# Attention: softmax normaliser folded into the head norm, sample-key reductions moved from DVE to Pool, sample steps rescheduled

A Trainium2 kernel in raw Bass, reviewed for correctness before it was run.

## The reference

~~~python
import math
import jax, jax.numpy as jnp
from jax import lax
import numpy as np
D_MODEL = 1024
BATCH = 1
SEQ = 512
DEPTH = 2
DEC_BATCH = 8
DEC_SEQ = 1
PAST_LEN = 256
PAGE_SIZE = 128
N_A = DEPTH // 2
N_B = DEPTH - N_A
HEAD_DIM = 64
N_HEADS = D_MODEL // (2 * HEAD_DIM)
QK_DIM = N_HEADS * 2 * HEAD_DIM
V_DIM = N_HEADS * 2 * HEAD_DIM
D_FF = ((8 * D_MODEL // 3 + 255) // 256) * 256
CONV_WIDTH = 31
ROPE_THETA = 10000.0
Q_BLOCK = 128
EPS = 1e-6
LAMBDA_STD = 0.1
kernel_name = "yoco_conformer_diffattn_step"
def rms_norm(x, g):
    xf = x.astype(jnp.float32)
    y = xf * lax.rsqrt(jnp.mean(xf * xf, axis=-1, keepdims=True) + EPS)
    return (y * g.astype(jnp.float32)).astype(x.dtype)
def layer_norm(x, g, b):
    xf = x.astype(jnp.float32)
    mu = jnp.mean(xf, axis=-1, keepdims=True)
    xc = xf - mu
    y = xc * lax.rsqrt(jnp.mean(xc * xc, axis=-1, keepdims=True) + EPS)
    return (y * g.astype(jnp.float32) + b.astype(jnp.float32)).astype(x.dtype)
def swiglu_ffn(x, w_in, w_out):
    gate, up = jnp.split(x @ w_in, 2, axis=-1)
    return (jax.nn.silu(gate) * up) @ w_out
def rope(x, pos):
    half = HEAD_DIM // 2
    freqs = ROPE_THETA ** (-jnp.arange(half, dtype=jnp.float32) * 2.0 / HEAD_DIM)
    ang = pos.astype(jnp.float32)[:, None] * freqs[None, :]
    cos = jnp.cos(ang)[None, :, None, None, :]
    sin = jnp.sin(ang)[None, :, None, None, :]
    xf = x.astype(jnp.float32)
    x1, x2 = xf[..., :half], xf[..., half:]
    out = jnp.concatenate([x1 * cos - x2 * sin, x2 * cos + x1 * sin], axis=-1)
    return out.astype(x.dtype)
def conv_module(x_n, prev, w_in, b_in, dw, dw_b, ln_g, ln_b, w_out, b_out):
    a, g = jnp.split(x_n @ w_in + b_in, 2, axis=-1)
    u = a * jax.nn.sigmoid(g)
    full = jnp.concatenate([prev.astype(u.dtype), u], axis=1)
    c = lax.conv_general_dilated(
        full, dw[:, None, :].astype(u.dtype), window_strides=(1,), padding='VALID',
        dimension_numbers=('NWC', 'WIO', 'NWC'), feature_group_count=D_MODEL)
    c = layer_norm(c + dw_b, ln_g, ln_b)
    out = jax.nn.silu(c) @ w_out + b_out
    return out, full[:, -(CONV_WIDTH - 1):]
def diff_attention(q, q_pos, k, v, k_pos, lam):
    b, nq = q.shape[0], q.shape[1]
    blk = Q_BLOCK if nq % Q_BLOCK == 0 else nq
    nb = nq // blk
    qb = q.reshape(b, nb, blk, N_HEADS, 2, HEAD_DIM).transpose(1, 0, 2, 3, 4, 5)
    pb = q_pos.reshape(nb, blk)
    scale = HEAD_DIM ** -0.5
    def one_block(args):
        qi, pi = args
        s = jnp.einsum('bqhcd,bkhcd->bhcqk', qi, k).astype(jnp.float32) * scale
        mask = k_pos[None, :] <= pi[:, None]
        s = jnp.where(mask, s, -jnp.inf)
        p = jax.nn.softmax(s, axis=-1)
        a = p[:, :, 0] - lam * p[:, :, 1]
        return jnp.einsum('bhqk,bkhe->bqhe', a.astype(v.dtype), v)
    o = lax.map(one_block, (qb, pb))
    return o.transpose(1, 0, 2, 3, 4).reshape(b, nq, N_HEADS, 2 * HEAD_DIM)
def setup_inputs(seed: int = 0) -> dict:
    key = jax.random.key(seed)
    ks = jax.random.split(key, 32)
    n_pages = PAST_LEN // PAGE_SIZE
    n_pool = (DEC_BATCH * n_pages * 5) // 4
    f32 = jnp.float32
    nrm = lambda k, shape, s: jax.random.normal(k, shape, f32) * s
    gain = lambda k, shape: 1.0 + 0.02 * jax.random.normal(k, shape, f32)
    page_table = jax.random.permutation(ks[5], n_pool)[:DEC_BATCH * n_pages]
    page_table = page_table.reshape(DEC_BATCH, n_pages).astype(jnp.int32)
    return {
        "x_prompt": nrm(ks[0], (BATCH, SEQ, D_MODEL), 1.0),
        "x_sample": nrm(ks[1], (DEC_BATCH, DEC_SEQ, D_MODEL), 1.0),
        "state_conv": nrm(ks[2], (N_A, DEC_BATCH, CONV_WIDTH - 1, D_MODEL), 0.5),
        "cache_k": nrm(ks[3], (n_pool, PAGE_SIZE, N_HEADS, 2 * HEAD_DIM), 1.0),
        "cache_v": nrm(ks[4], (n_pool, PAGE_SIZE, N_HEADS, 2 * HEAD_DIM), 1.0),
        "page_table": page_table,
        "norm_ffn": gain(ks[6], (DEPTH, 2, D_MODEL)),
        "ffn_w_in": nrm(ks[7], (DEPTH, 2, D_MODEL, 2 * D_FF), D_MODEL ** -0.5),
        "ffn_w_out": nrm(ks[8], (DEPTH, 2, D_FF, D_MODEL), D_FF ** -0.5),
        "norm_mix": gain(ks[9], (DEPTH, D_MODEL)),
        "conv_w_in": nrm(ks[10], (N_A, D_MODEL, 2 * D_MODEL), D_MODEL ** -0.5),
        "conv_b_in": nrm(ks[11], (N_A, 2 * D_MODEL), 0.02),
        "conv_dw": nrm(ks[12], (N_A, CONV_WIDTH, D_MODEL), CONV_WIDTH ** -0.5),
        "conv_dw_b": nrm(ks[13], (N_A, D_MODEL), 0.02),
        "conv_ln_g": gain(ks[14], (N_A, D_MODEL)),
        "conv_ln_b": nrm(ks[15], (N_A, D_MODEL), 0.02),
        "conv_w_out": nrm(ks[16], (N_A, D_MODEL, D_MODEL), D_MODEL ** -0.5),
        "conv_b_out": nrm(ks[17], (N_A, D_MODEL), 0.02),
        "kv_norm": gain(ks[18], (D_MODEL,)),
        "w_kv": nrm(ks[19], (D_MODEL, QK_DIM + V_DIM), D_MODEL ** -0.5),
        "w_q": nrm(ks[20], (N_B, D_MODEL, QK_DIM), D_MODEL ** -0.5),
        "lambda_q1": nrm(ks[21], (N_B, HEAD_DIM), LAMBDA_STD),
        "lambda_k1": nrm(ks[22], (N_B, HEAD_DIM), LAMBDA_STD),
        "lambda_q2": nrm(ks[23], (N_B, HEAD_DIM), LAMBDA_STD),
        "lambda_k2": nrm(ks[24], (N_B, HEAD_DIM), LAMBDA_STD),
        "subln_g": gain(ks[25], (N_B, 2 * HEAD_DIM)),
        "w_o": nrm(ks[26], (N_B, V_DIM, D_MODEL), V_DIM ** -0.5),
        "norm_final": gain(ks[27], (D_MODEL,)),
    }
def reference(x_prompt, x_sample, state_conv, cache_k, cache_v, page_table,
              norm_ffn, ffn_w_in, ffn_w_out, norm_mix,
              conv_w_in, conv_b_in, conv_dw, conv_dw_b, conv_ln_g, conv_ln_b,
              conv_w_out, conv_b_out, kv_norm, w_kv, w_q,
              lambda_q1, lambda_k1, lambda_q2, lambda_k2, subln_g, w_o, norm_final):
    def run(x, pos, conv_prev, past_k, past_v):
        b, s = x.shape[0], x.shape[1]
        conv_states = []
        k_new = v_new = k_all = v_all = k_pos = None
        for l in range(DEPTH):
            if l == N_A:
                kv = rms_norm(x, kv_norm) @ w_kv
                k_new = rope(kv[..., :QK_DIM].reshape(b, s, N_HEADS, 2, HEAD_DIM), pos)
                k_new = k_new.reshape(b, s, N_HEADS, 2 * HEAD_DIM)
                v_new = kv[..., QK_DIM:].reshape(b, s, N_HEADS, 2 * HEAD_DIM)
                if past_k is None:
                    k_all, v_all, k_pos = k_new, v_new, pos
                else:
                    k_all = jnp.concatenate([past_k.astype(k_new.dtype), k_new], axis=1)
                    v_all = jnp.concatenate([past_v.astype(v_new.dtype), v_new], axis=1)
                    k_pos = jnp.arange(k_all.shape[1], dtype=jnp.int32)
                k_all = k_all.reshape(b, -1, N_HEADS, 2, HEAD_DIM)
            x = x + 0.5 * swiglu_ffn(rms_norm(x, norm_ffn[l, 0]), ffn_w_in[l, 0], ffn_w_out[l, 0])
            h = rms_norm(x, norm_mix[l])
            if l < N_A:
                mix, st = conv_module(h, conv_prev[l], conv_w_in[l], conv_b_in[l],
                                      conv_dw[l], conv_dw_b[l], conv_ln_g[l], conv_ln_b[l],
                                      conv_w_out[l], conv_b_out[l])
                conv_states.append(st)
            else:
                j = l - N_A
                lam_init = 0.8 - 0.6 * math.exp(-0.3 * l)
                lam = (jnp.exp(jnp.sum(lambda_q1[j].astype(jnp.float32) * lambda_k1[j].astype(jnp.float32)))
                       - jnp.exp(jnp.sum(lambda_q2[j].astype(jnp.float32) * lambda_k2[j].astype(jnp.float32)))
                       + lam_init)
                q = rope((h @ w_q[j]).reshape(b, s, N_HEADS, 2, HEAD_DIM), pos)
                o = diff_attention(q, pos, k_all, v_all, k_pos, lam)
                o = rms_norm(o, subln_g[j]) * (1.0 - lam_init)
                mix = o.reshape(b, s, V_DIM) @ w_o[j]
            x = x + mix
            x = x + 0.5 * swiglu_ffn(rms_norm(x, norm_ffn[l, 1]), ffn_w_in[l, 1], ffn_w_out[l, 1])
        return rms_norm(x, norm_final), jnp.stack(conv_states, axis=0), k_new, v_new
    pos_p = jnp.arange(x_prompt.shape[1], dtype=jnp.int32)
    prev_p = jnp.zeros((N_A, x_prompt.shape[0], CONV_WIDTH - 1, D_MODEL), x_prompt.dtype)
    y_prompt, conv_p, k_p, v_p = run(x_prompt, pos_p, prev_p, None, None)
    n_dec, past_len = page_table.shape[0], page_table.shape[1] * PAGE_SIZE
    past_k = cache_k[page_table].reshape(n_dec, past_len, N_HEADS, 2 * HEAD_DIM)
    past_v = cache_v[page_table].reshape(n_dec, past_len, N_HEADS, 2 * HEAD_DIM)
    pos_s = past_len + jnp.arange(x_sample.shape[1], dtype=jnp.int32)
    y_sample, conv_s, k_s, v_s = run(x_sample, pos_s, state_conv, past_k, past_v)
    return (y_prompt, y_sample, conv_p, k_p, v_p, conv_s, k_s, v_s)
_drawn_inputs = setup_inputs
def setup_inputs(seed=0):
    import zlib
    import numpy as np
    out = dict(_drawn_inputs(seed))
    spreads = {}
    factors = {'norm_ffn': 3.76,
     'norm_mix': 2.667,
     'conv_b_in': 2.754,
     'conv_ln_g': 3.259,
     'conv_ln_b': 2.867,
     'kv_norm': 2.906,
     'lambda_q1': 4.077,
     'lambda_k1': 6.874,
     'subln_g': 41.346,
     'norm_final': 9.702,
     'conv_b_out': 5.392}
    for name, (base, spread) in spreads.items():
        noise = np.random.default_rng([zlib.crc32(name.encode()), seed]).standard_normal(out[name].shape)
        drawn = base * np.exp(spread * noise) if base else spread * noise
        out[name] = __import__('jax').numpy.asarray(drawn.astype(out[name].dtype))
    for name, factor in factors.items():
        out[name] = (out[name] * factor).astype(out[name].dtype)
    return out
~~~

## The kernel before

This version passed the check below.

Parts that the change does not touch are left out, as marked.

~~~python
import math
from contextlib import ExitStack
import numpy as np
import concourse.bass as bass
from concourse import mybir
from concourse.alu_op_type import AluOpType as ALU
F32 = mybir.dt.float32
F32R = mybir.dt.float32r
BF16 = mybir.dt.bfloat16
I32 = mybir.dt.int32
ACT = mybir.ActivationFunctionType
AX = mybir.AxisListType
P = 128
D = 1024
KD = D // P
SEQ = 512
NS = 8
T = SEQ + NS
HALF = T // 2
FF = 2816
KF = FF // P
HEADS = 8
HD = 64
CW = 31
PAST = 256
PAGE = 128
NPG = PAST // PAGE
NPOOL = NS * NPG * 5 // 4
EPS = 1e-6
SCALE = HD ** -0.5
LAM_INIT = 0.8 - 0.6 * math.exp(-0.3 * 1)
KW = KF // 2
MIX = KF - KD
NEG = -1.0e30
VEC = {}
# ... lines 36 to 40 left out
NVEC = _at
C_ID, C_ROT, C_MASK, C_PAIR, C_EVEN, C_ODD = 0, P, 2 * P, 3 * P, 3 * P + HD, 3 * P + HD + 1
NCST = C_ODD + 1
DVE_TAPS, POOL_TAPS, PE_TAPS = 13, 12, 6
LAST_TAPS = (11, 8, 12)
# ... lines 46 to 81 left out
def trunk(nc, xT, vec_d, cst_d, rope_d, lam_d, stateT, state, cache_k, cache_v, pages, w_in, w_out, c_in, c_out,
          w_kv, w_q, w_o, y_d, conv_d, new_state_d, k_d, v_d, vs_d):
    q_dram = nc.dram_tensor("q_dram", (NS, D), F32, kind="Internal").ap()
    phases = plan(w_in, w_out, c_in, c_out, w_kv, w_q, w_o)
    KIND = {}
# ... lines 87 to 89 left out
    with ExitStack() as ctx:
        def sb(name, shape, dt=F32):
            return ctx.enter_context(nc.sbuf_tensor(name, shape, dt))
        def sem(name):
            return ctx.enter_context(nc.semaphore(name))
        cursor = [-(-nc.sbuf_base // 32) * 32]
        top = cursor[0]
        def place(name, shape, dt=F32, at=None):
            size = int(np.prod(shape[1:])) * (2 if dt == BF16 else 4)
            if at is None:
                at = cursor[0]
                cursor[0] += -(-size // 32) * 32
# ... lines 102 to 116 left out
        t_act = place("t_act", [P, 2, T])
        t_out = place("t_out", [P, 2, T])
        vec = place("vec", [P, NVEC])
        cst = place("cst", [P, NCST])
        ones_d = place("ones_d", [P, P])
        ident_b = place("ident_b", [P, P], BF16)
        mask_b = place("mask_b", [P, P], BF16)
        v_s = place("v_s", [P, HEADS, NS])
        neglam = place("neglam", [P, 1])
        pairco = place("pairco", [P, 1])
        sub_g = place("sub_g", [P, 1])
        lam_s = place("lam_s", [1, 8])
        pages_s = place("pages_s", [1, NS * NPG], I32)
        mx = place("mx", [P, 2, 2])
        nmx = place("nmx", [P, 2, 2])
        lsum = place("lsum", [P, 2, 2])
        rl = place("rl", [P, 2, 2])
        rl2 = place("rl2", [P, 2])
        mx_s = place("mx_s", [P, 4])
        var = place("var", [P, 6])
        inv = place("inv", [P, 6])
        minus_half = place("minus_half", [P, 6])
        assert cursor[0] <= nc.sbuf_usable_end, cursor[0]
        sb("fence", [P, (cursor[0] - top) // 4])
        XG, HH, HL = where["xg_hi"][0], where["h_hi"][0], where["h_lo"][0]
        room = MIX * T * 4
        def over(base, size, items):
            made, at = [], base
            for name, shape in items:
                made.append(place(name, shape, at=at))
                at = where[name][1]
            assert at <= base + size, (items, at - base - size)
# ... lines 149 to 155 left out
        cs_k, v_tok = over(HH, room, [("cs_k", [P, 2, T]), ("v_tok", [P, KD, SEQ])])
        qT, cs_q, pr = over(HL, room, [("qT", [P, KD, T]), ("cs_q", [P, 2, T]), ("pr", [P, 2, 2, SEQ])])
        kT, at_n, aT, s_dec, p_dec, an_dec = over(HH, room, [
            ("kT", [P, KD, T]), ("at_n", [P, 2, SEQ]), ("aT", [P, 2, SEQ]), ("s_dec", [P, NPG, NS, 2 * HEADS]),
            ("p_dec", [P, PAST + 1]), ("an_dec", [P, NS, HEADS])])
        vT, page = over(XG, 2 * KD * T * 4, [("vT", [P, SEQ // P, D]), ("page", [P, 4, D])])
        page_4, = over(where["cs_q"][0], 2 * T * 4, [("page_4", [P, D])])
        tg0 = where["t_gate"][0]
        qb, kprod = over(tg0, 6 * T * 4, [("qb", [P, 2, D]), ("kprod", [P, D])])
        av, = over(XG, SEQ // P * D * 4, [("av", [HD, D])])
        at_dec, own, dec_o, dec_sq, dec_n, z_dec = over(tg0 + D * 4, 2 * D * 4, [("at_dec", [P, NPG, NS, HD + HEADS])] + [
            (n, [P, HD]) for n in ("own", "dec_o", "dec_sq", "dec_n")] + [("z_dec", [P, NS, HEADS, 2])])
        K_SLOTS = [page[:, i, :] for i in range(4)] + [page_4[:, :]]
        V_SLOTS = K_SLOTS + [qb[:, 0, :]]
        ps_all = ctx.enter_context(nc.psum_tensor("ps_all", [P, 8, 512], F32))
# ... lines 171 to 228 left out
        qb_full = [sem(f"qb_full{s}") for s in range(2)]
        v_page_used = sem("v_page_used")
        scores_done = sem("scores_done")
        max_done = sem("max_done")
        exp_done = sem("exp_done")
        a_done = sem("a_done")
        aT_done = sem("aT_done")
        aT_copied = sem("aT_copied")
        o_done = sem("o_done")
        o_squared = sem("o_squared")
        o_stat, o_var, o_inv, o_spread = sem("o_stat"), sem("o_var"), sem("o_inv"), sem("o_spread")
        o_normed = sem("o_normed")
        o_hi_made = sem("o_hi_made")
        o_lo_made = sem("o_lo_made")
        kprod_done = sem("kprod_done")
        kred_done = sem("kred_done")
        d_new, d_scores, d_max, d_exp, d_weights = (sem(n) for n in ("d_new", "d_scores", "d_max", "d_exp", "d_weights"))
        d_turned, d_turned_read, d_out, d_squared, d_stat, d_normed = (
            sem(n) for n in ("d_turned", "d_turned_read", "d_out", "d_squared", "d_stat", "d_normed"))
        d_inv, d_spread = sem("d_inv"), sem("d_spread")
        d_cleared, d_av_copied, d_av_turned = sem("d_cleared"), sem("d_av_copied"), sem("d_av_turned")
        glu_pad = sem("glu_pad")
        win_done = sem("win_done")
        final_done = sem("final_done")
        N_IN = 16 * 4
        N_KV_OUT = 16 * (2 * KD + 1)
        N_OUT = 16 * (KD + 2)
        block = ctx.enter_context(nc.Block())
        def groups(engine, ph, body, first=False, last=False):
            a, b = int(first), ph.groups - int(last)
            if ph.groups <= 2:
# ... lines 260 to 273 left out
        def coming(ph, g, c):
            if c < 2:
                return ph, g, c + 2
            if isinstance(g, int) and g == ph.groups - 1:
                return (ph.next, 0, c - 2) if ph.next else None
            return ph, g + 1, c - 2
        def col(name, i):
            at = VEC[name] + i
            return vec[:, at:at + 1] if isinstance(at, int) else vec[:, bass.ds(at, 1)]
        def at(tensor, m):
            return tensor[:, m, :] if isinstance(m, int) else tensor[:, bass.ds(m, 1), :].rearrange("p a t -> p (a t)")
        def gain(s, k):
            name, i = (("ffn", 0), ("mix", 0), ("ffn", 1), ("kv", 0), ("ffn", 2), ("mix", 1), ("ffn", 3))[s]
            return col(name, KD * i + k)
        SET_AFTER = {("down", 0): 1, ("conv_out", 0): 2, ("down", 1): 3, ("down", 2): 5, ("o", 0): 6, ("down", 3): None}
        SUMS_BEFORE = {("down", 0): KD, ("conv_out", 0): 2 * KD, ("down", 1): 3 * KD, ("down", 2): 4 * KD,
                       ("o", 0): 5 * KD, ("down", 3): 6 * KD}
        MID_HI, MID_GATE, MID_DVE = 4, 7, 7
        Q0 = KIND["q"][0].unit0
        K0 = KIND["k"][0].unit0
        V0 = KIND["v"][0].unit0
        STEPS = HEADS * (SEQ // P)
        SCORES_AT = NS * NPG + 7
        TURN_AT = SCORES_AT + 4
        BLOCKS = tuple(s * HALF + at for s in range(2) for at in (0, P, HALF - P))
        def shares(m):
            return LAST_TAPS if isinstance(m, int) and m == KD - 1 else (DVE_TAPS, POOL_TAPS, PE_TAPS)
        def diagonal(m, i):
            return diag[:, (m + i // PE_TAPS) % 2 if isinstance(m, int) else m, i % PE_TAPS, :]
        def fresh(ph):
            return ph.kind in ("up", "conv_in", "k", "q") and not (ph.kind == "up" and ph.j == 2)
        @block.sync
        def _(sp):
            def load_chunk(ph, g, c):
                n = ph.chunk0 + 4 * g + c
                if not (isinstance(n, int) and n < 4):
                    wait_then_address(sp, weights_ready, n - 3)
                dst = raw[:, c, 0:ph.tiles * P].rearrange("p (k c) -> p k c", c=P)
# ... lines 312 to 315 left out
            def load_page(i):
                if i >= len(K_SLOTS):
                    sp.wait_ge(kprod_done, i - len(K_SLOTS) + 1)
                s = i % len(K_SLOTS)
                sp.dma_start(K_SLOTS[s], page_of(i, cache_k)).then_inc(k_page_full[s], 16)
            def load_q(b):
                if b >= 2:
                    sp.wait_ge(kprod_done, NPG * (b - 1))
                sp.dma_start(qb[:, b % 2, :], q_dram[b:b + 1, :].broadcast_to([P, D])).then_inc(qb_full[b % 2], 16)
            def load_v_page(i):
                if i == 0:
                    sp.wait_ge(kprod_done, NS * NPG)
                if i >= len(V_SLOTS):
                    sp.wait_ge(v_page_used, i - len(V_SLOTS) + 1)
# ... lines 330 to 369 left out
        def _(pe):
            def chunk(ph, g, c, made=None):
                n = ph.chunk0 + 4 * g + c
                u = ph.unit0 + (4 * g + c if ph.per == 1 else 2 * g + c // 2)
# ... lines 374 to 464 left out
            def scores(s):
# ... lines 466 to 476 left out
                mm.then_inc(scores_done, 1)
            def turn_a(s):
                pe.wait_ge(a_done, s + 1)
                if s >= 2:
# ... lines 481 to 513 left out
            def sample_scores():
                pe.wait_ge(o_normed, SCORES_AT // 4)
                pe.wait_ge(kred_done, NS * NPG)
                pe.wait_ge(d_new, 3)
                for g in range(NPG):
                    nc.tensor.transpose(ps_all[:, 7, g * P:(g + 1) * P], s_dec[:, g].rearrange("p b j -> p (b j)"),
                                        cst[:, C_ID:C_ID + P])
                nc.tensor.matmul(ps_all[:, 7, PAST:PAST + 1], z_dec[:, :, :, :].rearrange("p b h c -> p (b h c)"),
                                 ones_d[:, 0:1], start=True, stop=True).then_inc(d_scores, 1)
            def turn_samples():
                pe.wait_ge(o_normed, TURN_AT // 4)
                pe.wait_ge(d_weights, 1)
                for g in range(NPG):
                    nc.tensor.matmul(ps_all[:, 7, g * HD:(g + 1) * HD], p_dec[:, g * P:(g + 1) * P],
                                     cst[:, C_PAIR:C_PAIR + HD], start=True, stop=True)
                nc.tensor.matmul(ps_all[:, 7, 2 * HD:3 * HD], p_dec[:, PAST:PAST + 1].broadcast_to([P, P]),
                                 cst[:, C_PAIR:C_PAIR + HD], start=True, stop=True).then_inc(d_turned, 1)
            def sample_values(i):
                b, g = divmod(i, NPG)
                weights = at_dec[:, g].rearrange("p b c -> p (b c)")[:, b * HD:(b + 1) * HD]
                pe.wait_ge(v_page_full[i % len(V_SLOTS)], 16 * (i // len(V_SLOTS) + 1))
                for c in range(2):
                    mm = nc.tensor.matmul(ps_all[0:HD, 2 + c, :], weights, V_SLOTS[i % len(V_SLOTS)][:, c * SEQ:(c + 1) * SEQ],
                                          start=i == 0, stop=i == NS * NPG - 1)
                mm.then_inc(v_page_used, 1)
            def attention():
                pe.wait_ge(rope_done, 2 * KD)
                turn_q()
                pe.wait_ge(drained, Q0 + KD)
                pe.wait_ge(in_kt, 16)
                pe.wait_ge(const_done, 4)
                scores(0)
                scores(1)
                pe.wait_ge(q_copied, 1)
                for s in range(STEPS + 3):
                    if s + 2 < STEPS:
                        scores(s + 2)
                    if 1 <= s <= STEPS:
                        if s == 1:
                            pe.wait_ge(in_vt, 16)
                        values(s - 1)
                    if s < STEPS:
                        turn_a(s)
                    h, t = divmod(s - 5, 4)
                    if t == 0 and 0 <= h < HEADS:
                        if s == SCORES_AT + 2:
                            pe.wait_ge(d_exp, 1)
                        if s == TURN_AT + 2:
                            pe.wait_ge(d_turned_read, 1)
                        head_stat(h)
                    if t == 1 and 0 <= h < HEADS:
                        head_spread(h)
                    if s == SCORES_AT:
                        sample_scores()
                    if s == TURN_AT:
                        turn_samples()
                    if s >= STEPS:
                        for i in range(*((0, 6), (6, 10), (10, NS * NPG))[s - STEPS]):
                            sample_values(i)
                pe.wait_ge(d_av_copied, 2)
                for h in range(HEADS):
                    mm = nc.tensor.matmul(ps_all[:, 0, h * NS:(h + 1) * NS], av[:, h * P:(h + 1) * P],
                                          cst[0:HD, C_ID + h:C_ID + HD:HEADS], start=True, stop=True)
                mm.then_inc(d_av_turned, 1)
                pe.wait_ge(d_squared, 1)
# ... lines 579 to 634 left out
        def _(act):
# ... lines 636 to 777 left out
                act.wait_ge(chunk_used, ph.chunk0 + ph.chunks)
                for m in range(KD):
                    x_hi(4, m)
                store_v(KD - 1)
                act.wait_ge(vs_copied, KD)
                act.dma_start(vs_d, v_s[:, :, :]).then_inc(kv_out, 16)
            def attention():
                def exps(s):
                    keys = (s % 4 + 1) * P
                    act.wait_ge(max_done, s + 1)
                    if s >= 2:
                        act.wait_ge(a_done, s - 1)
                    for c in range(2):
                        e = nc.scalar.activation(pr[:, s % 2, c, 0:keys], ps_all[:, 2 * (s % 2) + c, 0:keys], ACT.Exp,
                                                 scale=SCALE, bias=nmx[:, s % 2, c:c + 1],
                                                 accum_out=lsum[:, s % 2, c:c + 1])
                    e.then_inc(exp_done, 1)
                act.wait_ge(q_turned, 1)
                nc.scalar.activation(kprod[0:NS, :].rearrange("p (a c) -> p a c", a=2), ps_all[0:NS, 4:6, :], ACT.Copy
                                     ).then_inc(q_copied, 1)
                act.wait_ge(q_copied, 1)
                act.dma_start(q_dram, kprod[0:NS, :]).then_inc(q_stored, 16)
                exps(0)
                for s in range(STEPS + 5):
                    if s + 1 < STEPS:
                        exps(s + 1)
                    if s < STEPS:
                        keys = (s % 4 + 1) * P
                        act.wait_ge(aT_done, s + 1)
                        nc.scalar.activation(aT[:, s % 2, 0:keys], ps_all[:, 4 + s % 2, 0:keys], ACT.Copy
                                             ).then_inc(aT_copied, 1)
                    if s == SCORES_AT + 1:
                        act.wait_ge(d_max, 2)
                        nc.scalar.activation(p_dec[:, :], ps_all[:, 7, 0:PAST + 1], ACT.Exp, scale=SCALE, bias=mx_s[:, 1:2],
                                             accum_out=mx_s[:, 2:3]).then_inc(d_exp, 1)
                    h, t = divmod(s - 8, 4)
                    if t == 0 and 0 <= h < HEADS:
                        act.wait_ge(o_normed, h + 1)
                        nc.scalar.activation(h_hi[:, MIX + h, 0:SEQ], sq[:, 1, 0:SEQ], ACT.Copy, scale=sub_g[:, 0:1]
                                             ).then_inc(o_hi_made, 1)
                    h, t = divmod(s - 4, 4)
                    if t == 0 and 0 <= h < HEADS:
                        act.wait_ge(o_done, h + 1)
                        nc.scalar.activation(acc[:, 0:SEQ], ps_all[:, 6, :], ACT.Copy)
                        nc.scalar.activation(sq[:, 0, 0:SEQ], ps_all[:, 6, :], ACT.Square).then_inc(o_squared, 1)
                act.wait_ge(v_page_used, NS * NPG)
                nc.scalar.activation(av[:, SEQ:D], ps_all[0:HD, 3, :], ACT.Copy).then_inc(d_av_copied, 1)
                act.wait_ge(d_out, 2)
# ... lines 826 to 846 left out
        def _(dve):
            links = [0]
            def link(instruction):
                links[0] += 1
                instruction.then_inc(dve_self, 1)
# ... lines 852 to 867 left out
            def rms(squares=ps_var):
                made[0] += 1
                dve.wait_ge(var_done, made[0])
                nc.vector.tensor_scalar(var[:, :], squares, EPS, None, ALU.add).then_inc(var_read, 1)
                dve.wait_ge(spread_done, made[0])
                nc.vector.tensor_copy(halves(rstd[:, :]), ps_stat).then_inc(rstd_made, 1)
# ... lines 874 to 883 left out
            dve.wait_ge(lam_step, 1)
            nc.vector.tensor_reduce(lam_s[0:1, 0:2], lam_prod[0:1, :, :], AX.X, ALU.add).then_inc(lam_step, 1)
            dve.wait_ge(lam_step, 3)
            nc.vector.tensor_scalar(lam_s[0:1, 4:5], lam_s[0:1, 3:4], lam_s[0:1, 2:3], LAM_INIT, ALU.subtract, ALU.subtract
# ... lines 888 to 907 left out
            def residual(ph):
                s = SET_AFTER[ph.kind, ph.j]
                def body(g):
                    for c in range(4):
# ... lines 912 to 915 left out
                        if last:
                            op, by = {"down": (ALU.mult, 0.5), "o": (ALU.mult, 1.0)}.get(ph.kind) or (ALU.add, col("b_out", m))
                            xm = halves(at(x, m))
                            nc.vector.scalar_tensor_tensor(xm, unit[slot], by, xm, op, ALU.add).then_inc(drained, 1)
                        ahead(ph, g, c)
                        if last and s is not None:
# ... lines 922 to 941 left out
            def finish(m, q):
                a = conv[:, m, 0:SEQ] if isinstance(m, int) else conv[:, bass.ds(m, 1), 0:SEQ].rearrange("p a t -> p (a t)")
                dve.wait_ge(pe_tapped, m + 1)
                nc.vector.tensor_tensor(a, a, ps_all[:, 4 + q, :], ALU.add).then_inc(joined, 1)
                dve.wait_ge(joined, m + 1)
                dve.wait_ge(tap_added, (POOL_TAPS - 1) * m + shares(m)[1] - 1)
                nc.vector.tensor_tensor(a, a, conv_p[:, q, :], ALU.add).then_inc(conv_done, 1)
            def conv_in(ph):
                nc.vector.memset(glu[:, :, 0:CW - 1], 0.0).then_inc(glu_pad, 1)
# ... lines 951 to 955 left out
                def body(g):
                    for q in range(2):
# ... lines 958 to 963 left out
                        nc.vector.scalar_tensor_tensor(glu[:, q, CW - 1:CW - 1 + T], t_out[:, q, :], col("b_in", m), t_act[:, q, :],
                                                       ALU.add, ALU.mult).then_inc(glu_done, 1)
                        ahead(ph, g, 2 * q + 1)
                        dve.wait_ge(glu_done, m + 1)
# ... lines 968 to 979 left out
                        cs = conv[:, m, SEQ:T] if isinstance(m, int) else conv[:, bass.ds(m, 1), SEQ:T].rearrange("p a t -> p (a t)")
                        nc.vector.tensor_reduce(cs, swin[:, :, :].rearrange("p j b -> p b j"), AX.X, ALU.add).then_inc(win_done, 1)
                        dve.wait_ge(win_done, 4 * m + 4)
                        nc.vector.tensor_scalar(cs, cs, col("dw_b", m), None, ALU.add)
# ... lines 984 to 1034 left out
                            dve.wait_ge(vs_copied, m - 1)
                        scaled(t_gate[:, m % 2, :], m % 2).then_inc(drained, 1)
                        ahead(ph, g, c)
                for m in range(KD):
                    x_lo(4, m)
                dve.wait_ge(v_turned, KD)
                dve.wait_ge(vs_copied, KD)
            def attention():
                def maxima(s):
                    keys = (s % 4 + 1) * P
                    dve.wait_ge(scores_done, s + 1)
                    link(nc.vector.tensor_reduce(mx[:, s % 2, :], ps_all[:, 2 * (s % 2):2 * (s % 2) + 2, 0:keys], AX.X, ALU.max))
                    nc.vector.tensor_scalar(nmx[:, s % 2, :], mx[:, s % 2, :], -SCALE, None, ALU.mult).then_inc(max_done, 1)
                def combine(s):
                    e, keys = s % 2, (s % 4 + 1) * P
                    dve.wait_ge(exp_done, s + 1)
                    link(nc.vector.reciprocal(rl[:, e, :], lsum[:, e, :]))
                    link(nc.vector.tensor_tensor(rl2[:, e:e + 1], rl[:, e, 1:2], neglam[:, :], ALU.mult))
                    link(nc.vector.tensor_scalar(pr[:, e, 1, 0:keys], pr[:, e, 1, 0:keys], rl2[:, e:e + 1], None, ALU.mult))
                    if s >= 2:
                        dve.wait_ge(aT_done, s - 1)
                    nc.vector.scalar_tensor_tensor(at_n[:, e, 0:keys], pr[:, e, 0, 0:keys], rl[:, e, 0:1], pr[:, e, 1, 0:keys],
                                                   ALU.mult, ALU.add).then_inc(a_done, 1)
                def own_scores():
                    nc.vector.memset(z_dec[:, :, :, :], 0.0).then_inc(d_new, 1)
                    dve.wait_ge(d_new, 1)
                    for c in range(2):
                        rows = slice(c * HD, (c + 1) * HD)
                        nc.vector.scalar_tensor_tensor(z_dec[rows, :, :, c].rearrange("p b h -> p h b"), qT[rows, :, SEQ:T], float(D),
                                                       kT[rows, :, SEQ:T], ALU.mult, ALU.mult).then_inc(d_new, 1)
                def sample_maxima():
                    dve.wait_ge(d_scores, 1)
                    nc.vector.tensor_reduce(mx_s[:, 0:1], ps_all[:, 7, 0:PAST + 1], AX.X, ALU.max).then_inc(d_max, 1)
                    dve.wait_ge(d_max, 1)
                    nc.vector.tensor_scalar(mx_s[:, 1:2], mx_s[:, 0:1], -SCALE, None, ALU.mult).then_inc(d_max, 1)
                def sample_weights():
                    dve.wait_ge(d_exp, 1)
                    link(nc.vector.reciprocal(mx_s[:, 3:4], mx_s[:, 2:3]))
                    link(nc.vector.tensor_tensor(mx_s[:, 0:1], mx_s[:, 3:4], pairco[:, :], ALU.mult))
                    nc.vector.tensor_scalar(p_dec[:, :], p_dec[:, :], mx_s[:, 0:1], None, ALU.mult).then_inc(d_weights, 1)
                def take_weights():
                    dve.wait_ge(d_turned, 1)
                    dve.wait_ge(d_cleared, 1)
                    link(nc.vector.tensor_copy(an_dec[:, :, :], ps_all[:, 7, 2 * HD:3 * HD].rearrange("p (b h) -> p b h", b=NS)))
                    nc.vector.tensor_copy(at_dec[:, :, :, 0:HEADS], ps_all[:, 7, 0:2 * HD].rearrange("p (g b h) -> p g b h", g=NPG, b=NS)
                                          ).then_inc(d_turned_read, 1)
                    nc.vector.tensor_tensor(own[:, :].rearrange("p (h b) -> p h b", h=HEADS), an_dec[:, :, :].rearrange("p b h -> p h b"),
                                            v_s[:, :, :], ALU.mult).then_inc(d_out, 1)
                maxima(0)
                maxima(1)
                for s in range(STEPS + 6):
                    if s < STEPS:
                        combine(s)
                    if s + 2 < STEPS:
                        maxima(s + 2)
                    h, t = divmod(s - 6, 4)
                    if t == 0 and 0 <= h < HEADS:
                        dve.wait_ge(o_stat, h + 1)
                        nc.vector.tensor_scalar(var[:, 0:SEQ // P], ps_all[:, 7, 0:SEQ // P], D / P, EPS, ALU.mult, ALU.add).then_inc(o_var, 1)
                    if t == 1 and 0 <= h < HEADS:
                        dve.wait_ge(o_spread, h + 1)
                        nc.vector.tensor_tensor(sq[:, 1, 0:SEQ], ps_all[:, 7, :], acc[:, 0:SEQ], ALU.mult).then_inc(o_normed, 1)
                    h, t = divmod(s - 9, 4)
                    if t == 0 and 0 <= h < HEADS:
                        dve.wait_ge(o_hi_made, h + 1)
                        nc.vector.scalar_tensor_tensor(h_lo[:, MIX + h, 0:SEQ], sq[:, 1, 0:SEQ], sub_g[:, 0:1], h_hi[:, MIX + h, 0:SEQ],
                                                       ALU.mult, ALU.subtract).then_inc(o_lo_made, 1)
                    if s == 4 + NS * NPG:
                        own_scores()
                    if s == SCORES_AT + 1:
                        sample_maxima()
                    if s == SCORES_AT + 2:
                        sample_weights()
                    if s == TURN_AT + 1:
                        take_weights()
                    if 4 <= s < 4 + NS * NPG:
                        b, g = divmod(s - 4, NPG)
                        dve.wait_ge(kprod_done, s - 3)
                        nc.vector.tensor_reduce(s_dec[:, g, b, :], kprod[:, :].rearrange("p (j d) -> p j d", d=HD), AX.X,
                                                ALU.add).then_inc(kred_done, 1)
                dve.wait_ge(v_page_used, NS * NPG)
                nc.vector.tensor_copy(av[:, 0:SEQ], ps_all[0:HD, 2, :]).then_inc(d_av_copied, 1)
                dve.wait_ge(d_av_turned, 1)
                dve.wait_ge(d_out, 1)
                nc.vector.tensor_tensor(dec_o[:, :], ps_all[:, 0, 0:HD], own[:, :], ALU.add).then_inc(d_out, 1)
                dve.wait_ge(d_stat, 1)
                nc.vector.tensor_scalar(var[0:HD, 0:1], ps_all[0:HD, 3, 0:1], D / P, EPS, ALU.mult, ALU.add).then_inc(d_inv, 1)
                dve.wait_ge(d_spread, 1)
                nc.vector.tensor_tensor(dec_n[:, :], ps_all[:, 3, 0:HD], dec_o[:, :], ALU.mult).then_inc(d_normed, 1)
                dve.wait_ge(o_hi_made, HEADS + 1)
                nc.vector.scalar_tensor_tensor(h_lo[:, MIX:KF, SEQ:T], dec_n[:, :].rearrange("p (h b) -> p h b", h=HEADS),
                                               sub_g[:, 0:1], h_hi[:, MIX:KF, SEQ:T], ALU.mult, ALU.subtract).then_inc(o_lo_made, 1)
            for ph in phases:
                if fresh(ph):
                    rms()
# ... lines 1130 to 1144 left out
            for m in range(KD):
                nc.vector.scalar_tensor_tensor(x[:, m, :], x[:, m, :], col("final", m), rstd[:, :], ALU.mult, ALU.mult
                                               ).then_inc(final_done, 1)
        @block.gpsimd
        def _(pool):
            nc.gpsimd.memset(ones_d[:, :], 1.0 / D).then_inc(const_done, 1)
            nc.gpsimd.memset(minus_half[:, :], -0.5).then_inc(const_done, 1)
            sums, squares = [0], [0]
            def add_tile(m, src):
                if m == 0:
                    i = nc.gpsimd.tensor_copy(acc[:, :], src)
                else:
                    pool.wait_ge(summed, sums[0])
                    i = nc.gpsimd.tensor_tensor(acc[:, :], acc[:, :], src, ALU.add)
                i.then_inc(summed, 1)
                sums[0] += 1
            def add_squares():
                for m in range(KD):
                    squares[0] += 1
                    pool.wait_ge(squared, squares[0])
                    add_tile(m, sq[:, m % 2, :])
            def up(ph):
                def body(g):
                    for q in range(2):
                        p = ph.pair0 + 2 * g + q
                        pool.wait_ge(act_done, p + 1)
                        nc.gpsimd.tensor_tensor(t_gate[:, q, :], t_act[:, q, :], rstd[:, :], ALU.mult).then_inc(act_scaled, 1)
                        pool.wait_ge(h_hi_made, ph.h0 + 2 * g + q + 1)
                        nc.gpsimd.tensor_tensor(at(h_lo, 2 * g + q), t_out[:, q, :], at(h_hi, 2 * g + q), ALU.subtract
                                                ).then_inc(h_ready, 1)
                groups(pool, ph, body)
            def load_for(ph):
                if ph.kind in ("conv_in", "k", "q"):
                    pool.wait_ge(chunk_used, ph.chunk0)
                if ph.kind == "conv_in":
                    pool.dma_start(window[:, :, 0:CW - 1, :], stateT).then_inc(in_state, 16)
                elif ph.kind == "k":
                    pool.dma_start(cs_k[:, :, :], rope_d).then_inc(in_rope[0], 16)
                elif ph.kind == "q":
                    pool.dma_start(cs_q[:, :, :], rope_d).then_inc(in_rope[1], 16)
                    pool.wait_ge(kv_out, N_KV_OUT)
                    pool.dma_start(kT[:, :, :], k_d).then_inc(in_kt, 16)
            def conv_in(ph):
                for m in range(KD):
                    if m >= 2:
                        pool.wait_ge(conv_done, m - 1)
                    for i in range(1, shares(m)[1]):
                        pool.wait_ge(tap_made, POOL_TAPS * m + i + 1)
                        if i == 1:
                            s = nc.gpsimd.tensor_tensor(conv_p[:, m % 2, :], tap[:, 0, :], tap[:, 1, :], ALU.add)
                        else:
                            pool.wait_ge(tap_added, (POOL_TAPS - 1) * m + i - 1)
                            s = nc.gpsimd.tensor_tensor(conv_p[:, m % 2, :], conv_p[:, m % 2, :], tap[:, i % 3, :], ALU.add)
                        s.then_inc(tap_added, 1)
                squares[0] += KD
                rms()
            def rotary(ph):
                r0, u0 = (0, K0) if ph.kind == "k" else (KD, Q0)
                cs, out = (cs_k, k_new) if ph.kind == "k" else (cs_q, qT)
                def both(r):
                    pool.wait_ge(sin_done, r + 1)
                    pool.wait_ge(cos_done, r + 1)
                    nc.gpsimd.tensor_tensor(out[:, r - r0, :], t_act[:, r % 2, :], t_out[:, r % 2, :], ALU.add
                                            ).then_inc(rope_done, 1)
                pool.wait_ge(in_rope[ph.kind == "q"], 16)
                for r in range(r0, r0 + KD):
                    pool.wait_ge(drained, u0 + r - r0 + 1)
                    nc.gpsimd.tensor_tensor(t_act[:, r % 2, :], t_gate[:, r % 2, :], cs[:, 0, :], ALU.mult).then_inc(cos_done, 1)
                    if r > r0:
                        both(r - 1)
                both(r0 + KD - 1)
            def attention():
                pool.wait_ge(chunk_used, KIND["o"][0].chunk0)
                pool.dma_start(vT[:, :, :], v_d.rearrange("(t p) f -> p t f", p=P)).then_inc(in_vt, 16)
                def head_power(h):
                    pool.wait_ge(o_var, h + 1)
                    power(SEQ // P).then_inc(o_inv, 1)
                for i in range(NS * NPG):
                    b = i // NPG
                    pool.wait_ge(k_page_full[i % len(K_SLOTS)], 16 * (i // len(K_SLOTS) + 1))
                    if i % NPG == 0:
                        pool.wait_ge(qb_full[b % 2], 16 * (b // 2 + 1))
                    if i:
                        pool.wait_ge(kred_done, i)
                    nc.gpsimd.tensor_tensor(kprod[:, :], K_SLOTS[i % len(K_SLOTS)], qb[:, b % 2, :], ALU.mult
                                            ).then_inc(kprod_done, 1)
                    if i % 4 == 2:
                        head_power(i // 4)
                pool.wait_ge(kred_done, NS * NPG)
                nc.gpsimd.memset(at_dec[:, :, :, :], 0.0).then_inc(d_cleared, 1)
                for h in range(NS * NPG // 4, HEADS):
                    head_power(h)
                pool.wait_ge(d_inv, 1)
                power(1, HD).then_inc(d_inv, 1)
            def power(n, rows=P):
                return nc.gpsimd.tensor_tensor(inv[0:rows, 0:n], var[0:rows, 0:n], minus_half[0:rows, 0:n], ALU.pow)
            made = [0]
            def rms():
                made[0] += 1
                pool.wait_ge(var_read, made[0])
                power(len(BLOCKS)).then_inc(inv_made, 1)
            add_squares()
            for ph in phases:
                load_for(ph)
                if fresh(ph):
                    rms()
# ... lines 1251 to 1258 left out
                elif ph.kind == "v":
                    for m in range(KD):
                        pool.wait_ge(drained, V0 + m + 1)
                        nc.gpsimd.tensor_copy(v_s[:, m, :], t_gate[:, m % 2, SEQ:T]).then_inc(vs_copied, 1)
                else:
                    add_squares()
            rms()
def kernel(**inputs):
# ... lines 1267 to 1302 left out
    args = [nc.dram_tensor(n, v.shape, mybir.dt.from_np(v.dtype), kind="ExternalInput").ap() for n, v in ins.items()]
    args += [nc.dram_tensor(n, s, F32, kind="ExternalOutput").ap() for n, s in outs.items()]
# ... lines 1305 to 1315 left out
~~~

## The change

The change takes work off the Vector engine in the attention phase. The combine step leaves each head's output scaled by the first softmax sum, and that scale cancels in the sub-layer RMS norm once EPS is multiplied by the square of the sum, which `eps_l` holds. The reduction of the sample queries' key products moves to Pool as a tree of halving adds. The sample score and weight steps start four steps later to give Pool time, and PE now issues each transpose ahead of the previous step's value matmuls.

~~~diff
--- before.py
+++ after.py
@@ -128,10 +128,11 @@
         lam_s = place("lam_s", [1, 8])
         pages_s = place("pages_s", [1, NS * NPG], I32)
         mx = place("mx", [P, 2, 2])
         nmx = place("nmx", [P, 2, 2])
-        lsum = place("lsum", [P, 2, 2])
-        rl = place("rl", [P, 2, 2])
+        lsum = place("lsum", [P, 2, SEQ // P, 2])
+        rl = place("rl", [P, 2])
+        eps_l = place("eps_l", [P, SEQ // P])
         rl2 = place("rl2", [P, 2])
         mx_s = place("mx_s", [P, 4])
         var = place("var", [P, 6])
         inv = place("inv", [P, 6])
@@ -240,8 +241,9 @@
         o_normed = sem("o_normed")
         o_hi_made = sem("o_hi_made")
         o_lo_made = sem("o_lo_made")
         kprod_done = sem("kprod_done")
+        kfolded = sem("kfolded")
         kred_done = sem("kred_done")
         d_new, d_scores, d_max, d_exp, d_weights = (sem(n) for n in ("d_new", "d_scores", "d_max", "d_exp", "d_weights"))
         d_turned, d_turned_read, d_out, d_squared, d_stat, d_normed = (
             sem(n) for n in ("d_turned", "d_turned_read", "d_out", "d_squared", "d_stat", "d_normed"))
@@ -292,9 +294,9 @@
         Q0 = KIND["q"][0].unit0
         K0 = KIND["k"][0].unit0
         V0 = KIND["v"][0].unit0
         STEPS = HEADS * (SEQ // P)
-        SCORES_AT = NS * NPG + 7
+        SCORES_AT = NS * NPG + 11
         TURN_AT = SCORES_AT + 4
         BLOCKS = tuple(s * HALF + at for s in range(2) for at in (0, P, HALF - P))
         def shares(m):
             return LAST_TAPS if isinstance(m, int) and m == KD - 1 else (DVE_TAPS, POOL_TAPS, PE_TAPS)
@@ -547,14 +549,14 @@
                 pe.wait_ge(q_copied, 1)
                 for s in range(STEPS + 3):
                     if s + 2 < STEPS:
                         scores(s + 2)
+                    if s < STEPS:
+                        turn_a(s)
                     if 1 <= s <= STEPS:
                         if s == 1:
                             pe.wait_ge(in_vt, 16)
                         values(s - 1)
-                    if s < STEPS:
-                        turn_a(s)
                     h, t = divmod(s - 5, 4)
                     if t == 0 and 0 <= h < HEADS:
                         if s == SCORES_AT + 2:
                             pe.wait_ge(d_exp, 1)
@@ -789,9 +791,9 @@
                         act.wait_ge(a_done, s - 1)
                     for c in range(2):
                         e = nc.scalar.activation(pr[:, s % 2, c, 0:keys], ps_all[:, 2 * (s % 2) + c, 0:keys], ACT.Exp,
                                                  scale=SCALE, bias=nmx[:, s % 2, c:c + 1],
-                                                 accum_out=lsum[:, s % 2, c:c + 1])
+                                                 accum_out=lsum[:, s // 4 % 2, s % 4, c:c + 1])
                     e.then_inc(exp_done, 1)
                 act.wait_ge(q_turned, 1)
                 nc.scalar.activation(kprod[0:NS, :].rearrange("p (a c) -> p a c", a=2), ps_all[0:NS, 4:6, :], ACT.Copy
                                      ).then_inc(q_copied, 1)
@@ -1046,15 +1048,15 @@
                     link(nc.vector.tensor_reduce(mx[:, s % 2, :], ps_all[:, 2 * (s % 2):2 * (s % 2) + 2, 0:keys], AX.X, ALU.max))
                     nc.vector.tensor_scalar(nmx[:, s % 2, :], mx[:, s % 2, :], -SCALE, None, ALU.mult).then_inc(max_done, 1)
                 def combine(s):
                     e, keys = s % 2, (s % 4 + 1) * P
+                    l0, l1 = (lsum[:, s // 4 % 2, s % 4, c:c + 1] for c in range(2))
                     dve.wait_ge(exp_done, s + 1)
-                    link(nc.vector.reciprocal(rl[:, e, :], lsum[:, e, :]))
-                    link(nc.vector.tensor_tensor(rl2[:, e:e + 1], rl[:, e, 1:2], neglam[:, :], ALU.mult))
-                    link(nc.vector.tensor_scalar(pr[:, e, 1, 0:keys], pr[:, e, 1, 0:keys], rl2[:, e:e + 1], None, ALU.mult))
+                    link(nc.vector.reciprocal(rl[:, e:e + 1], l1))
+                    link(nc.vector.scalar_tensor_tensor(rl2[:, e:e + 1], l0, neglam[:, 0:1], rl[:, e:e + 1], ALU.mult, ALU.mult))
                     if s >= 2:
                         dve.wait_ge(aT_done, s - 1)
-                    nc.vector.scalar_tensor_tensor(at_n[:, e, 0:keys], pr[:, e, 0, 0:keys], rl[:, e, 0:1], pr[:, e, 1, 0:keys],
+                    nc.vector.scalar_tensor_tensor(at_n[:, e, 0:keys], pr[:, e, 1, 0:keys], rl2[:, e:e + 1], pr[:, e, 0, 0:keys],
                                                    ALU.mult, ALU.add).then_inc(a_done, 1)
                 def own_scores():
                     nc.vector.memset(z_dec[:, :, :, :], 0.0).then_inc(d_new, 1)
                     dve.wait_ge(d_new, 1)
@@ -1084,35 +1086,35 @@
                 maxima(1)
                 for s in range(STEPS + 6):
                     if s < STEPS:
                         combine(s)
+                    if s < STEPS and s % 4 == 3:
+                        l0 = lsum[:, s // 4 % 2, :, 0]
+                        link(nc.vector.scalar_tensor_tensor(eps_l[:, :], l0, EPS, l0, ALU.mult, ALU.mult))
                     if s + 2 < STEPS:
                         maxima(s + 2)
                     h, t = divmod(s - 6, 4)
                     if t == 0 and 0 <= h < HEADS:
                         dve.wait_ge(o_stat, h + 1)
-                        nc.vector.tensor_scalar(var[:, 0:SEQ // P], ps_all[:, 7, 0:SEQ // P], D / P, EPS, ALU.mult, ALU.add).then_inc(o_var, 1)
+                        nc.vector.scalar_tensor_tensor(var[:, 0:SEQ // P], ps_all[:, 7, 0:SEQ // P], D / P, eps_l[:, :], ALU.mult, ALU.add
+                                                       ).then_inc(o_var, 1)
                     if t == 1 and 0 <= h < HEADS:
                         dve.wait_ge(o_spread, h + 1)
                         nc.vector.tensor_tensor(sq[:, 1, 0:SEQ], ps_all[:, 7, :], acc[:, 0:SEQ], ALU.mult).then_inc(o_normed, 1)
                     h, t = divmod(s - 9, 4)
                     if t == 0 and 0 <= h < HEADS:
                         dve.wait_ge(o_hi_made, h + 1)
                         nc.vector.scalar_tensor_tensor(h_lo[:, MIX + h, 0:SEQ], sq[:, 1, 0:SEQ], sub_g[:, 0:1], h_hi[:, MIX + h, 0:SEQ],
                                                        ALU.mult, ALU.subtract).then_inc(o_lo_made, 1)
-                    if s == 4 + NS * NPG:
+                    if s == SCORES_AT - 1:
+                        dve.wait_ge(kred_done, NS * NPG)
                         own_scores()
                     if s == SCORES_AT + 1:
                         sample_maxima()
                     if s == SCORES_AT + 2:
                         sample_weights()
                     if s == TURN_AT + 1:
                         take_weights()
-                    if 4 <= s < 4 + NS * NPG:
-                        b, g = divmod(s - 4, NPG)
-                        dve.wait_ge(kprod_done, s - 3)
-                        nc.vector.tensor_reduce(s_dec[:, g, b, :], kprod[:, :].rearrange("p (j d) -> p j d", d=HD), AX.X,
-                                                ALU.add).then_inc(kred_done, 1)
                 dve.wait_ge(v_page_used, NS * NPG)
                 nc.vector.tensor_copy(av[:, 0:SEQ], ps_all[0:HD, 2, :]).then_inc(d_av_copied, 1)
                 dve.wait_ge(d_av_turned, 1)
                 dve.wait_ge(d_out, 1)
@@ -1218,8 +1220,10 @@
                 pool.dma_start(vT[:, :, :], v_d.rearrange("(t p) f -> p t f", p=P)).then_inc(in_vt, 16)
                 def head_power(h):
                     pool.wait_ge(o_var, h + 1)
                     power(SEQ // P).then_inc(o_inv, 1)
+                folds = [0]
+                PAGES_PER_HEAD = 3
                 for i in range(NS * NPG):
                     b = i // NPG
                     pool.wait_ge(k_page_full[i % len(K_SLOTS)], 16 * (i // len(K_SLOTS) + 1))
                     if i % NPG == 0:
@@ -1227,13 +1231,23 @@
                     if i:
                         pool.wait_ge(kred_done, i)
                     nc.gpsimd.tensor_tensor(kprod[:, :], K_SLOTS[i % len(K_SLOTS)], qb[:, b % 2, :], ALU.mult
                                             ).then_inc(kprod_done, 1)
-                    if i % 4 == 2:
-                        head_power(i // 4)
+                    pool.wait_ge(kprod_done, i + 1)
+                    products, width = kprod[:, :].rearrange("p (j d) -> p j d", d=HD), HD // 2
+                    while width > 1:
+                        nc.gpsimd.tensor_tensor(products[:, :, 0:width], products[:, :, 0:width], products[:, :, width:2 * width],
+                                                ALU.add).then_inc(kfolded, 1)
+                        folds[0] += 1
+                        pool.wait_ge(kfolded, folds[0])
+                        width //= 2
+                    nc.gpsimd.tensor_tensor(s_dec[:, i % NPG, b, :], products[:, :, 0], products[:, :, 1], ALU.add
+                                            ).then_inc(kred_done, 1)
+                    if i % PAGES_PER_HEAD == PAGES_PER_HEAD - 1:
+                        head_power(i // PAGES_PER_HEAD)
                 pool.wait_ge(kred_done, NS * NPG)
                 nc.gpsimd.memset(at_dec[:, :, :, :], 0.0).then_inc(d_cleared, 1)
-                for h in range(NS * NPG // 4, HEADS):
+                for h in range(NS * NPG // PAGES_PER_HEAD, HEADS):
                     head_power(h)
                 pool.wait_ge(d_inv, 1)
                 power(1, HD).then_inc(d_inv, 1)
             def power(n, rows=P):
~~~

## The check

The check is the build for the chip, then a run in the instruction-level simulator with its race detector on. The run must end, and the outputs must be finite and agree with the reference within bounds. The ways it can end:

A. it passes
B. a data race: two accesses to the same memory (SBUF, PSUM or DRAM) that nothing orders, a PSUM bank conflict among them
C. a semaphore race: a wait that different increments can meet, or an increment or clear that is not ordered with a wait and can change what the wait sees
D. deadlock or hang: instructions wait on each other for ever, whether the build finds the cycle, the simulator stops, or the run times out
E. NaN or inf turns up in an output or on the way
F. wrong values: finite, but they differ from the reference by more than the check allows
G. a read of memory that was never written or still holds another tile's data, or an access out of bounds
H. the build refuses the kernel: no space, an operand or instruction that the hardware rules do not allow, or a check of the builder such as low-precision accumulation
I. the chip stops the program with an error

## The review, before the run

**Constants.** `STEPS` is 32. `SCORES_AT` goes from 23 to 27, and `TURN_AT` from 27 to 31. Everything already tied to these two constants moves by four steps. Everything tied to `STEPS` stays where it was.

**`at_dec` (least trusted).** Pool clears it, then DVE writes the weights in `take_weights` at DVE step `TURN_AT + 1` = 32 and signals `d_turned_read`. PE reads it as the stationary operand in `sample_values`.

The only wait in `sample_values` is `pe.wait_ge(v_page_full[...])`, which tracks the V page DMA. PE's only wait on the weights is `if s == TURN_AT + 2: pe.wait_ge(d_turned_read, 1)`, ahead of `head_stat`.
- Before: that wait fell at step 29. The first `sample_values` is at `s >= STEPS`, step 32, so all 16 calls followed it.
- After: the wait falls at step 33, ahead of `head_stat(7)`. Step 32 already issues `range(0, 6)`, so six calls come before it.

At PE step 32 the other work is `values(31)`. Its body is not shown, but its natural inputs are `aT_copied` and `in_vt`. ACT's step 31 does not depend on `d_turned_read` either.

DVE can start `take_weights` only after `d_turned`, which `turn_samples` raises at PE step 31. Nothing then holds PE back until DVE's copy ends. The Trainium skill's architecture page says engines run in parallel and synchronise only through semaphores.

The bytes do overlap. For i = 0 the stationary window is columns 0..63 of `at_dec[:, 0]`, and DVE writes columns 0..7 of that block. For i = 2 (b = 1) the window is 64..127, and the write is at 72..79. If PE wins it multiplies by Pool's zeros, so the values would be wrong too.

**Pool's clear of `at_dec`.** This is ordered. The memset precedes `head_power(5)` on Pool, and PE needs that `o_inv` at step 26.

**`kprod` folds.** Each product waits for `kred_done` i, and the first fold waits for `kprod_done` i+1. Widths 32, 16, 8, 4, 2 each wait on `kfolded`, and the last add of columns 0 and 1 gives `kred_done`. That makes 80 `kfolded` and 16 `kred_done`, matching the waits.

**`z_dec` over `kprod`.** `dve.wait_ge(kred_done, NS * NPG)` before `own_scores` covers the reuse.

**Pool progress.** `head_power(0..4)` runs at i = 2, 5, 8, 11, 14. Head 4 needs DVE step 22, and DVE blocks on `kred_done` only at step 26. Heads 5 to 7 follow the loop. There is no cycle.

**Bank 7.** At step 27 PE waits for `o_normed` 6, and head 5's spread was at 26. At step 31 it waits for 7, and head 6's spread was at 30. `head_stat(6)` at 29 waits for `d_exp`, and `head_stat(7)` at 33 waits for `d_turned_read`. The bank itself is safe.

**`lsum`.** A slot is rewritten by `exps(s + 8)`, which waits for `a_done` s+7, so `combine(s + 6)` is done. For s = 4h that is past the `eps_l` read at DVE step 4h+3.

**`eps_l`.** It is written at 4h+3, read at 4h+6 and rewritten at 4h+7, all on DVE, and the links in `combine(4h+7)` stand between that read and the rewrite. The write is linked before its read.

**PE reorder.** `values(s-1)` still precedes `turn_a(s+1)`, whose `aT_done` gates the next write of that `aT` slot. The waits of `turn_a(s)` do not depend on `values(s-1)`.

**Numerics.** `at_n = pr1*(-lam*l0/l1) + pr0` is l0 times the old value. The variance gains l0² and so does EPS, so the norm is unchanged. Query rows and tiles match between `lsum`, `eps_l` and `var`. The tree sum is ordinary fp32.

**Build.** Space grows by about 64 bytes per partition and one semaphore is added. Each new DVE instruction has at most one PSUM tensor input.

Chances: A 5%, B 87%, C 1%, D 2%, E 0.5%, F 3%, G 0.5%, H 1%, I 0%.

Forecast: B

## The result

The version failed with a data race.

~~~text
RaceCondition: Single-core race (core 0)
WRITE(at_dec_113) without proper synchronization with prior op READ(at_dec_113) which is PE instruction #12391, but this WRITE is only synchronized with PE instructions through #12385.
Prior Instruction I-7479 :  PE Matmult out=[dt.float32@ps_all_set+1536:[[4096, 64], [1, 512]]] in=[dt.float32@page_108_set+512:[[4096, 128], [1, 512]], dt.float32@at_dec_113_set:[[1152, 128], [1, 64]]] start_tensor_calc=True stop_tensor_calc=False tile_size=(128, 64) tile_position=(0, 0)  update:S[v_page_used]++1
Current Instruction I-12967 : DVE TensorCopy wait:S[dve_self]>=108 out=[dt.float32@at_dec_113_set:[[1152, 128], [72, 16], [1, 8]]] in=[dt.float32@ps_all_set+3584:[[4096, 128], [1, 128]]]  update:S[d_turned_read]++1
~~~

## The repair

A later version passed the same check. Against the failing version:

~~~diff
--- before.py
+++ after.py
@@ -554,27 +554,27 @@
                         turn_a(s)
                     if 1 <= s <= STEPS:
                         if s == 1:
                             pe.wait_ge(in_vt, 16)
                         values(s - 1)
                     h, t = divmod(s - 5, 4)
                     if t == 0 and 0 <= h < HEADS:
                         if s == SCORES_AT + 2:
                             pe.wait_ge(d_exp, 1)
-                        if s == TURN_AT + 2:
-                            pe.wait_ge(d_turned_read, 1)
                         head_stat(h)
                     if t == 1 and 0 <= h < HEADS:
                         head_spread(h)
                     if s == SCORES_AT:
                         sample_scores()
                     if s == TURN_AT:
                         turn_samples()
+                    if s == TURN_AT + 1:
+                        pe.wait_ge(d_turned_read, 1)
                     if s >= STEPS:
                         for i in range(*((0, 6), (6, 10), (10, NS * NPG))[s - STEPS]):
                             sample_values(i)
                 pe.wait_ge(d_av_copied, 2)
                 for h in range(HEADS):
                     mm = nc.tensor.matmul(ps_all[:, 0, h * NS:(h + 1) * NS], av[:, h * P:(h + 1) * P],
                                           cst[0:HD, C_ID + h:C_ID + HD:HEADS], start=True, stop=True)
                 mm.then_inc(d_av_turned, 1)
                 pe.wait_ge(d_squared, 1)
~~~

## Which parts matter

Each of these was run through the same check:

- only the part of the repair at lines 563 to 564 (from `if s == TURN_AT + 2:`) of the failing version: failed with a data race, as before
- only the part of the repair at lines 572 to 572 (from `if s >= STEPS:`) of the failing version: passed the check

## Why

**The two instructions.** The PE matmul in the message is the second column half of `sample_values(0)`.
- Its output is `ps_all_set+1536`, and 1536 is 3 × 512, so it writes bank `2 + c` with c = 1.
- Its moving operand is `page_108_set+512`, the second half of slot 0.
- `start_tensor_calc=True` comes from `start=i == 0`.
- Its stationary operand is columns 0 to 63 of `at_dec`, which is b = 0, g = 0.

The DVE `TensorCopy` updates `d_turned_read`, so it is the second copy in `take_weights`. It writes 8 columns at the head of each of 16 blocks of 72, so its first block covers columns 0 to 7 of the window that PE reads.

**The fault.** `sample_values` waits only for its V page: `pe.wait_ge(v_page_full[...])`. The weights were guarded by one wait elsewhere, `if s == TURN_AT + 2: pe.wait_ge(d_turned_read, 1)`. That wait sits ahead of `head_stat`, inside the branch that handles bank 7.

Before the change `TURN_AT` was 27, so PE passed this wait at step 29. The V products start under `if s >= STEPS:`, and `STEPS` is 32. PE's program order therefore put the wait ahead of all of them.

The change sets `SCORES_AT = NS * NPG + 11`, which is 27, and `TURN_AT` becomes 31. The wait moves to step 33, but the V products still begin at step 32 with `range(0, 6)`. Six calls now come before the wait.

**How the message comes about.** DVE starts the copies in `take_weights` after `dve.wait_ge(d_turned, 1)`, which the last matmul of `turn_samples` raises at PE step 31. That wait orders DVE after PE's work up to that matmul only. PE then goes on to step 32 and `sample_values(0)` with no wait for DVE's copy. The message says the same thing in numbers: the write is ordered with PE through #12385, and the read is #12391.

The tool lists the read as the prior operation. In its order PE had therefore read the block before the weights were copied in, when it held what Pool's `memset` left.

**The repair.** The inserted lines `if s == TURN_AT + 1: pe.wait_ge(d_turned_read, 1)` stand at step 32, directly before `if s >= STEPS:`. `d_turned_read` is raised by the very copy that writes `at_dec`, so every `sample_values` call now follows that copy. This cures the fault, because it restores the missing order from producer to consumer and gives PE the weights. It does not merely quiet the checker.

The runs of parts decide the rest. The insertion alone passed. Removing the wait at `TURN_AT + 2` alone failed as before. That removal is tidying: a wait at step 32 already covers bank 7 for `head_stat(7)` at step 33 by program order.

The softmax normaliser change, `eps_l`, the `lsum` layout, the Pool folds and the swap of `turn_a` and `values` have no part in the fault. They all stand unchanged in the version that passed.

**Not settled.** The tool stops at one pair, so it does not say which of the other five calls at step 32 also ran early. It does not show how far the outputs would have been off.

## On a chip

It could do harm: PE could load zeros or partly written weights for the first V products and give wrong sample outputs with no error (not run). This rests on the code, which leaves the two engines unordered, and on the Trainium skill's page "Trainium Architecture — The Big Picture", which says that engines run in parallel and that unsynchronised access to the same memory is a real hazard.

## The review in hindsight

The review was right in letter and cause: it named `at_dec` as the buffer to trust least. The deciding step was to put numbers on the uses of the shifted constants: the wait at `TURN_AT + 2` went from 29 to 33, "Everything tied to `STEPS` stays where it was", and step 32 "already issues `range(0, 6)`".

It then closed the other ways out. `sample_values` waits only for the V page. `d_turned` orders DVE after PE but not PE after DVE. The column ranges of read and write overlap.

It also said that PE would multiply by Pool's zeros if it won, and the tool's order, with the read as the prior operation, agrees. The body of `values` was left out, so its reliance on "natural inputs" there could not be checked further. No real flaw shows.

## What to carry to other kernels

When a schedule constant moves, recompute every step number derived from it and compare it with those that stay fixed. A wait written for one hazard may also be the only order for another buffer, through program order alone. For each consumer, find the wait that covers its producer and check that it still comes first on that engine. Putting the wait directly before the consumer, as the repair does, makes that order plain to read.
